# A change to a kernel

A Trainium2 kernel in Tile. Each change is traced through the code before it is run; then its result is given, and at the end why.

## The inputs

From the reference program:

~~~python
D_MODEL = 1024
BATCH = 1
SEQ = 2048
DEPTH = 1
DEC_BATCH = 8
DEC_SEQ = 1
PAST_LEN = 16384
PAGE_SIZE = 128
N_META = 16
POOL_WIDTH = D_MODEL // 2
POOL_WINDOWS = (2, 4, 8, 16)
POOL_GROUPS = len(POOL_WINDOWS)
POOL_GROUP_IN = POOL_WIDTH // POOL_GROUPS
POOL_GROUP_OUT = D_MODEL // POOL_GROUPS
POOL_HIST = max(POOL_WINDOWS) - 1
SSM_WIDTH = D_MODEL // 2
SSM_GROUP_CH = 16
SSM_GROUPS = SSM_WIDTH // SSM_GROUP_CH
SSM_STATE = 64
D_FF = 2816
CONV_W = 3
RMS_EPS = 1e-6
DT_MIN = 1e-3
DT_MAX = 1e-1
IN_COLS = POOL_WIDTH + SSM_WIDTH + 2 * D_MODEL
kernel_name = "hybrid_pool_s5_convffn_decode_step"
_first_inputs = setup_inputs
_narrow_inputs = setup_inputs
~~~

The reference program's inputs, by name, type and shape:

~~~text
x_prompt: float32 [1, 2048, 1024]
x_sample: float32 [8, 1, 1024]
state_pool: float32 [1, 8, 15, 512]
state_ssm_re: float32 [1, 8, 32, 64]
state_ssm_im: float32 [1, 8, 32, 64]
state_conv: float32 [1, 8, 2, 2816]
meta_tokens: float32 [16, 1024]
norm1_g: float32 [1, 1024]
w_in: float32 [1, 1024, 3072]
pool_w: float32 [1, 4, 128, 256]
pool_scale: float32 [1, 1024]
ssm_A_re: float32 [1, 32, 64]
ssm_A_im: float32 [1, 32, 64]
ssm_log_dt: float32 [1, 32]
ssm_B_re: float32 [1, 32, 64, 16]
ssm_B_im: float32 [1, 32, 64, 16]
ssm_C_re: float32 [1, 32, 16, 64]
ssm_C_im: float32 [1, 32, 16, 64]
ssm_D: float32 [1, 512]
w_glu: float32 [1, 512, 2048]
w_out: float32 [1, 1024, 1024]
norm2_g: float32 [1, 1024]
w_up: float32 [1, 1024, 5632]
conv_w: float32 [1, 3, 2816]
conv_b: float32 [1, 2816]
w_down: float32 [1, 2816, 1024]
norm_f_g: float32 [1024]
~~~

## The kernel

This version passes the check below. Parts that the changes do not touch are left out, as marked.

~~~python
import math
from contextlib import ExitStack
import concourse.bass as bass
import concourse.tile as tile
from concourse import mybir
from concourse.masks import make_identity
from concourse._compat import with_exitstack
F32 = mybir.dt.float32
F32R = mybir.dt.float32r
BF16 = mybir.dt.bfloat16
I32 = mybir.dt.int32
AF = mybir.ActivationFunctionType
ALU = mybir.AluOpType
MUL, ADD, SUB, MAX = ALU.mult, ALU.add, ALU.subtract, ALU.max
PSUM = bass.MemoryType.PSUM
DRAM = bass.MemoryType.DRAM
P = 128
D = 1024
KT = 8
DFF = 2816
NF = 22
NMETA = 16
NS = 8
EPS = 1e-6
G = 32
TC = 8
NCH = 258
UC = 16 + NCH
YC = 8 + NCH
MAGIC = 12582912.0
PIECES = [(0, 280), (280, 664), (664, 1048), (1048, 1432), (1432, 1816), (1816, 2072)]
PARTS = [(0, 1), (2, 3, 4, 5)]
SKIP = 14
NG = 2072 - SKIP
GP_PIECES = [(0, 266), (266, 650), (650, 1034), (1034, 1418), (1418, 1802), (1802, 2058)]
NH = 344
NSB = 3
NU = 2 * NH * NSB
NT = 1024
WIN = (2, 4, 8, 16)
def _bits(x, n):
    m, e = math.frexp(x)
    return math.ldexp(round(math.ldexp(m, n)), e - n)
# ... lines 44 to 50 left out
def hybrid_kernel(ctx, tc, x_prompt, x_sample, state_pool, state_re, state_im, state_conv, meta,
                  norm1_g, w_in, pool_w, pool_scale, A_re, A_im, log_dt, B_re, B_im, C_re, C_im,
                  ssm_D, w_glu, w_out, norm2_g, w_up, conv_w, conv_b, w_down, norm_f_g,
                  y_p, y_s, pool_p, re_p, im_p, conv_p, pool_s, re_s, im_s, conv_s,
                  dbg=None, stop=None):
    nc = tc.nc
    V, S, T, GP = nc.vector, nc.scalar, nc.tensor, nc.gpsimd
    dma, gdma = nc.sync.dma_start, nc.gpsimd.dma_start
    dbg = dbg or {}
    x_prompt, state_pool, state_conv = x_prompt[0], state_pool[0], state_conv[0]
    x_sample = x_sample.rearrange("b o d -> (b o) d")
    w_in, w_glu, w_out, w_up, w_down = w_in[0], w_glu[0], w_out[0], w_up[0], w_down[0]
    pool_w = pool_w[0]
    def pool(name, bufs=1, space=None, side=None):
        kw = dict(name=name, bufs=bufs)
        if space is not None:
            kw["space"] = space
        if side is not None:
            kw["side"] = side
        if space is not DRAM:
            kw["reuse_waits"] = "tile"
        return tc.tile_pool(**kw)
# ... lines 73 to 77 left out
    def bank(tag, name):
        return psum.tile([P, 512], F32, tag=tag, name=name, bufs=4)
    U1 = dram.tile([512, TC, UC], F32, name="U1")
    Y1 = dram.tile([512, TC, YC], F32, name="Y1")
    UP = dram.tile([512, 16 + 2064], F32, name="UP")
    PD = dram.tile([D, NG], F32, name="PD")
    GS = dram.tile([D, NG], F32, name="GS")
    TZ = dram.tile([G, P, P], F32, name="TZ")
    MG = [dram.tile([D, b - a], F32, name=f"MG{j}") for j, (a, b) in enumerate(GP_PIECES)]
    X2D = dram.tile([NG, D], F32, name="X2D")
    H2 = dram.tile([D, NU], F32, name="H2")
    SD = [dram.tile([DFF // 2, n, NT], F32, name=f"SD{i}") for i, n in enumerate((2, 2, 3))]
    ident = const.tile([P, P], F32, name="ident")
    make_identity(nc, ident)
    stT = const.tile([P, NS, 2, NF], F32, name="stT")
    colv = const.tile([P, 112], F32, name="colv")
    c_scale, c_cb, c_cw = 16, 24, 46
    warm = const.tile([P, 1], F32, name="warm")
    S.activation(warm, ident[:, 0:1], AF.Square)
    def col(i):
        return colv[:, i:i + 1]
    def split(raw, hi, lo, eng=None):
        S.copy(hi, raw)
        return (eng or V).tensor_tensor(lo, raw, hi.bitcast(F32), op=SUB)
    def load_w(srcs, name):
        raw = wpool.tile([P, 1024], F32, tag="raw", name=f"raw_{name}", bufs=2)
        hi = wpool.tile([P, 1024], F32R, tag="whi", name=f"whi_{name}", bufs=3)
        lo = wpool.tile([P, 1024], F32R, tag="wlo", name=f"wlo_{name}", bufs=3)
        n = 0
        for a, k, src in srcs:
            c = src.shape[-1]
            dst = raw[:, 0:k * (1024 // k)].rearrange("p (k c) -> p k c", k=k)[:, :, a:a + c]
            dma(dst, src)
        split(raw, hi, lo)
        return hi, lo
    def mm3(ps, wh, wl, xh, xl, start, stop):
        T.matmul(ps, wh, xh, start=start, stop=False)
        T.matmul(ps, wh, xl, start=False, stop=False)
        T.matmul(ps, wl, xh, start=False, stop=stop)
    def rest_parts(x, src, r):
        S.copy(x[:, :, 0:r], src)
        V.tensor_tensor(x[:, :, 32:32 + r], src, x[:, :, 0:r].bitcast(F32), op=SUB)
    def rest_products(ps, x, wh, wl, start, stop):
        if not stop:
            T.matmul(ps[0:64, :], x, wh, start=start, stop=False)
        T.matmul(ps[0:32, :], x[:, 0:32], wl, start=False, stop=False)
        if stop:
            T.matmul(ps[0:64, :], x, wh, start=False, stop=True)
    def rest_add(pl, x, ps, r, name):
        t = pl.tile([32, 512], F32, tag="rest", name=f"rest_{name}", bufs=1)[0:r]
        S.copy(t, ps[32:32 + r, :])
        V.tensor_tensor(x, ps[0:r, :], x, op=ADD)
        V.tensor_tensor(x, t, x, op=ADD)
    def rsqrt(pl, out, ss, n, name):
        v = pl.tile([P, 8], F32, tag="rs_v", name=f"rv_{name}", bufs=2)[:, :n]
        h = pl.tile([P, 8], F32, tag="rs_h", name=f"rh_{name}", bufs=2)[:, :n]
        t = pl.tile([P, 8], F32, tag="rs_t", name=f"rt_{name}", bufs=2)[:, :n]
        iy = pl.tile([P, 8], I32, tag="rs_i", name=f"ri_{name}", bufs=2)[:, :n]
# ... lines 136 to 144 left out
    def transpose_split(src, m, hi, lo, off, name):
        for q in range(2):
            ps = bank("B", f"ptr_{name}_{q}")
            v = ps.rearrange("p (k c) -> p k c", k=4)
            for k in range(4):
                kt = 4 * q + k
                T.transpose(v[:, k, 0:m], src[0:m, kt * P:(kt + 1) * P], ident[0:m, 0:m])
            dst = hi[:, 4 * q:4 * q + 4, off:off + m]
            S.copy(dst, v[:, :, 0:m])
            V.tensor_tensor(lo[:, 4 * q:4 * q + 4, off:off + m], v[:, :, 0:m], dst.bitcast(F32), op=SUB)
# ... lines 155 to 160 left out
    for j, (a, b) in enumerate(PIECES):
        hp = h0pool if j in PARTS[0] else h1pool
        hT.append((hp.tile([P, KT, b - a], F32R, name=f"hTh{j}"), hp.tile([P, KT, b - a], F32R, name=f"hTl{j}")))
    usp = evac.tile([P, 4, NS], F32, name="usp")
    ssum = evac.tile([P, 4, NS], F32, name="ssum")
    psamp = evac.tile([16, 512], F32, name="psamp")
    xctx = ExitStack()
    xpool = xctx.enter_context(pool("xpool", side="right"))
    g1B = xpool.tile([P, D], F32, name="g1B")
    def norm_piece(j):
# ... lines 171 to 179 left out
        ss = xpool.tile([P, 4], F32, tag="ss", name=f"ss_{j}", bufs=2)
        rs = xpool.tile([P, 4], F32, tag="rs", name=f"rs_{j}", bufs=2)
# ... lines 182 to 184 left out
        for i, (o, m, p0) in enumerate(tiles):
            xt = xpool.tile([P, D], F32, tag="xt", name=f"xt_{j}_{i}", bufs=4)
# ... lines 187 to 192 left out
            junk = xpool.tile([P, D], BF16, tag="junk", name=f"junk_{j}_{i}", bufs=1)
# ... lines 194 to 204 left out
    def proj(ps, w, j, skip=0):
        hi, lo = w
        xh, xl = hT[j]
        n = PIECES[j][1] - PIECES[j][0] - skip
        for kt in range(KT):
            mm3(ps[:, 0:n], hi[:, kt * P:(kt + 1) * P], lo[:, kt * P:(kt + 1) * P],
                xh[:, kt, skip:], xl[:, kt, skip:], kt == 0, kt == KT - 1)
    def w_in_tile(m, name):
        return load_w([(0, KT, w_in[:, m * P:(m + 1) * P].rearrange("(k p) c -> p k c", p=P))], name)
    def u_ssm(m, j, w):
# ... lines 215 to 218 left out
        us = evac.tile([P, TC * 50], F32, tag="ev", name=f"us_{m}_{j}", bufs=3)
# ... lines 220 to 235 left out
    def u_pool(m, j, w):
# ... lines 237 to 240 left out
        up = evac.tile([P, TC * 50], F32, tag="ev", name=f"up_{m}_{j}", bufs=3)
# ... lines 242 to 263 left out
    vrow = xpool.tile([P, P], F32, tag="sr", name="vrow", bufs=2)
    for r0, n, ap in ((0, 8, norm1_g), (8, 8, norm2_g), (16, 8, pool_scale), (24, NF, conv_b), (46, 3 * NF, conv_w)):
        src = ap.rearrange("o (k p) -> (o k) p", p=P) if ap is not conv_w else ap[0].rearrange("w (k p) -> (w k) p", p=P)
        dma(vrow[r0:r0 + n, 0:P], src)
    pt = bank("B", "pt_c")
# ... lines 269 to 282 left out
    for r0 in range(0, 352, P):
        n = min(P, 352 - r0)
        sr = xpool.tile([P, P], F32, tag="sr", name=f"sr_{r0}", bufs=2)
# ... lines 286 to 289 left out
    st = xpool.tile([120, 512], F32, name="st")
# ... lines 291 to 309 left out
    def pool_d(g, j):
# ... lines 311 to 314 left out
        ut = gpool.tile([P, 400], F32, tag="ut", name=f"ut_{g}_{j}_{len(hT)}", bufs=2)
# ... lines 316 to 318 left out
        while step < w:
            nxt = gpool.tile([P, 400], F32, tag=f"s{step % 3}", name=f"s_{g}_{j}_{step}", bufs=1)
# ... lines 321 to 324 left out
        d = gpool.tile([P, 384], F32, tag="d", name=f"d_{g}_{j}", bufs=1)
        dh = gpool.tile([P, 384], F32R, tag="dh", name=f"dh_{g}_{j}", bufs=2)
        dl = gpool.tile([P, 384], F32R, tag="dl", name=f"dl_{g}_{j}", bufs=2)
# ... lines 328 to 336 left out
    def gate_pool(g, part):
        pr = gpool.tile([P, 256], F32, tag="pwr", name=f"pwr_{g}_{part}", bufs=1)
        ph = gpool.tile([P, 256], F32R, tag="pwh", name=f"pwh_{g}_{part}", bufs=2)
        pl = gpool.tile([P, 256], F32R, tag="pwl", name=f"pwl_{g}_{part}", bufs=2)
# ... lines 341 to 343 left out
        for j in PARTS[part]:
# ... lines 345 to 347 left out
            for i in range(2):
# ... lines 349 to 353 left out
                sg = evac.tile([P, TC * 50], F32, tag="ev", name=f"sg_{m}_{j}", bufs=3)
# ... lines 355 to 359 left out
    def gate_ssm(m, part):
        w = w_in_tile(16 + m, f"gs{part}_{m}")
        for j in PARTS[part]:
# ... lines 363 to 367 left out
            sg = evac.tile([P, TC * 50], F32, tag="ev", name=f"gs_{m}_{j}", bufs=3)
# ... lines 369 to 373 left out
    X = sset.tile([P, G, 9], F32, name="X")
    Y = sset.tile([P, G, 9], F32, name="Y")
    X2 = sset.tile([P, G, 8], F32, name="X2")
    Y2 = sset.tile([P, G, 8], F32, name="Y2")
    TCt = sset.tile([P, G, 33], F32, name="TCt")
    TSt = sset.tile([P, G, 33], F32, name="TSt")
    R8 = sset.tile([P, G], F32, name="R8")
    HZ = sset.tile([P, 2 * P], F32, name="HZ")
    AH = sset.tile([P, 2 * P], F32, name="AH")
    DI = sset.tile([16, G, 16], F32, name="DI")
    FC = sset.tile([P, G], F32, name="FC")
    SM = sset.tile([P, NS, G], F32, name="SM")
    def ssm_setup():
        tctx = ExitStack()
        tp = tctx.enter_context(pool("tset", side="right"))
        H = 64
        def t32(name):
            return tp.tile([P, G], F32, name=name)
        arow = tp.tile([G, 256], F32, name="arow")
# ... lines 393 to 403 left out
        ei = tp.tile([P, G], I32, name="ei")
        def exp(out, x):
            V.tensor_scalar(x, x, 88.0, -87.0, op0=ALU.min, op1=MAX)
            V.tensor_scalar(ek, x, 1.0 / math.log(2.0), MAGIC, op0=MUL, op1=ADD)
            V.tensor_scalar(ek, ek, MAGIC, None, op0=SUB)
            V.scalar_tensor_tensor(er, ek, -LN2H, x, op0=MUL, op1=ADD)
            V.scalar_tensor_tensor(er, ek, -LN2L, er, op0=MUL, op1=ADD)
            V.tensor_scalar(ep, er, 1.0 / 5040, None, op0=MUL)
            for f in (720, 120, 24, 6, 2, 1):
                V.scalar_tensor_tensor(ep, ep, 1.0 / f, er, op0=ADD, op1=MUL)
            V.tensor_scalar(ek, ek, 127.0, 8388608.0, op0=ADD, op1=MUL)
            V.tensor_copy(ei, ek)
            V.scalar_tensor_tensor(out, ep, 1.0, ei.bitcast(F32), op0=ADD, op1=MUL)
        dt, th, mg = t32("dt"), t32("th"), t32("mg")
        exp(dt, ld)
        V.tensor_tensor(th, li, dt, op=MUL)
        V.tensor_tensor(er, lr, dt, op=MUL)
        ex = t32("ex")
        V.tensor_copy(ex, er)
        exp(mg, ex)
        R = tp.tile([P, G, 9], F32, name="R")
# ... lines 425 to 430 left out
        thr = tp.tile([P, G], F32R, name="thr")
# ... lines 432 to 435 left out
        def frac(x, tmp):
            V.tensor_scalar(tmp, x, MAGIC, None, op0=ADD)
            V.tensor_scalar(tmp, tmp, MAGIC, None, op0=SUB)
            V.tensor_tensor(x, x, tmp, op=SUB)
# ... lines 440 to 453 left out
        mul = tp.tile([P, 42], F32, name="mul")
# ... lines 455 to 460 left out
        hpi = tp.tile([P, 1], F32, name="hpi")
        GP.memset(hpi, math.pi / 2)
        for g0 in range(0, G, 8):
            gs = slice(g0, g0 + 8)
            ta = tp.tile([P, 8, 42], F32, tag="ta", name=f"ta_{g0}")
            tb = tp.tile([P, 8, 42], F32, tag="tb", name=f"tb_{g0}")
            td = tp.tile([P, 8, 42], F32, tag="td", name=f"td_{g0}")
# ... lines 468 to 503 left out
        cr = tp.tile([P, G, 8], F32, tag="ta", name="cr")
        ci = tp.tile([P, G, 8], F32, tag="tb", name="ci")
        ct = tp.tile([P, G, 8], F32, tag="td", name="ct")
# ... lines 507 to 518 left out
        xt_ = tp.tile([P, G, 9], F32, name="xt_")
# ... lines 520 to 523 left out
        hs = tp.tile([P, 2 * P], F32, name="hs")
        for c in range(2):
            rows = slice(c * P, (c + 1) * P)
            h = tp.tile([P, 256], F32, tag="h", name=f"h_{c}")
# ... lines 528 to 538 left out
        def bg(x):
            return x.rearrange("p (b g) -> p b g", b=NS)
# ... lines 541 to 543 left out
        dB = tp.tile([16, 512], F32, name="dB")
# ... lines 545 to 551 left out
        for _ in gate_ssm(m, 0):
            pass
    for g in range(4):
        for _ in gate_pool(g, 0):
# ... lines 556 to 558 left out
    BA = wk.tile([P, G, 16], F32, name="BA")
    BB = wk.tile([P, G, 16], F32, name="BB")
    CA = wk.tile([P, G, 16], F32, name="CA")
    CB = wk.tile([P, G, 16], F32, name="CB")
# ... lines 563 to 565 left out
    for dst, src in ((CA, C_re), (CB, C_im)):
        for q in range(4):
            cr_ = wk.tile([P, UC], F32, tag="u", name=f"crow_{dst.name}_{q}", bufs=3)[:, 0:P]
# ... lines 569 to 574 left out
    def wt(g, shape, tag, bufs=1):
        return wk.tile(shape, F32, tag=tag, name=f"{tag}_{g}", bufs=bufs)
    def outer(g, dst, ca, xa, cb, xb, n, op):
        t = wk.tile([P, 16, 9], F32, tag="t1", name=f"t1_{g}_{dst.name}", bufs=2)[:, :, 0:n]
        GP.tensor_tensor(dst, ca[:, g, :, None].to_broadcast([P, 16, n]), xa[:, None, :].to_broadcast([P, 16, n]), op=MUL)
        GP.tensor_tensor(t, cb[:, g, :, None].to_broadcast([P, 16, n]), xb[:, None, :].to_broadcast([P, 16, n]), op=MUL)
        GP.tensor_tensor(dst, dst, t, op=op)
    def ssm_matrices(g):
        e = wt(g, [P, 16, 9], "e", 3)
        f = wt(g, [P, 16, 8], "f", 2)
        outer(g, f, BA, X2[:, g, :], BB, Y2[:, g, :], 8, ADD)
        outer(g, e, CA, X[:, g, :], CB, Y[:, g, :], 9, ADD)
        held[g] = dict(e=e, f=f)
# ... lines 588 to 637 left out
        def turned(dst, x):
            V.tensor_tensor(dst[0:64], x[64:P], si[64:P], op=MUL)
            V.tensor_tensor(dst[64:P], x[0:64], si[0:64], op=MUL)
# ... lines 641 to 652 left out
    def ssm_outputs(g):
        h = held.pop(g)
        py = bank("B", f"pyo_{g}")
        T.matmul(py[:, 0:YC], h["tp"].rearrange("k p t -> k (p t)"), h["u"][:, 8:UC], start=True, stop=False)
        T.matmul(py[:, 0:YC], h["kc"].rearrange("k p t -> k (p t)"), h["gc"][:, 0:YC], start=False, stop=True)
        yo = wt(g, [P, YC], "yo", 2)
        S.copy(yo, py[:, 0:YC])
        nc.scalar.dma_start(Y1[16 * g:16 * g + 16].rearrange("p t c -> (p t) c"), yo)
    STAGES = (ssm_outputs, ssm_states, ssm_tables, ssm_turn, ssm_matrices)
    def ssm_step(i):
        for k, stage in enumerate(STAGES):
            g = i + k - (len(STAGES) - 1)
            if 0 <= g < G:
                stage(g)
    def gate_units():
        for g in range(4):
            yield from gate_pool(g, 1)
        for m in range(8):
            yield from gate_ssm(m, 1)
    n_units, n_steps, done = 64, G + len(STAGES) - 1, 0
    SSM_END = 56
# ... lines 674 to 684 left out
    fr = wk.tile([P, P], F32, tag="sst", name="fr", bufs=3)[0:G]
# ... lines 686 to 688 left out
    for c in range(2):
# ... lines 690 to 692 left out
        sm = wk.tile([P, P], F32, tag="sst", name=f"smo_{c}", bufs=3)
# ... lines 694 to 697 left out
    def col_tiles(j):
        a, b = GP_PIECES[j]
        out = [(0, 10, None)] if j == 0 else []
        o = 10 if j == 0 else 0
        while o < b - a:
            out.append((o, P, a + o - 10))
            o += P
        return out
# ... lines 706 to 709 left out
    z = [(zpool.tile([P, 4, b - a], F32R, name=f"zh{j}"), zpool.tile([P, 4, b - a], F32R, name=f"zl{j}"))
         for j, (a, b) in enumerate(GP_PIECES)]
    def z_piece(j):
# ... lines 713 to 717 left out
        for q in range(2):
            yt = zy.tile([P, 2, TC, 48], F32, tag="yt", name=f"yt_{j}_{q}", bufs=2)
# ... lines 720 to 722 left out
            zf = zy.tile([P, 2, 384], F32, tag="zf", name=f"zf_{j}_{q}", bufs=1 + (j > 1))
            if j == 0:
                yx = zy.tile([P, 2, 10], F32, tag="yx", name=f"yx_{q}", bufs=2)
# ... lines 726 to 734 left out
    def glu_w(i):
        return load_w([(0, 4, w_glu[:, i * P:(i + 1) * P].rearrange("(k p) c -> p k c", p=P)),
                       (P, 4, w_glu[:, D + i * P:D + (i + 1) * P].rearrange("(k p) c -> p k c", p=P))], f"glu{i}")
    def glu(i, w, js):
        wh, wl = w
        for j in js:
            a, b = GP_PIECES[j]
            n = b - a
            gt = zs.tile([P, 384], F32, tag="gt", name=f"gt_{i}_{j}", bufs=3)
            pt = zs.tile([P, 384], F32, tag="pt", name=f"pt_{i}_{j}", bufs=3)
# ... lines 745 to 753 left out
            sg = zs.tile([P, 384], F32, tag="sg", name=f"sgl_{i}_{j}", bufs=2)
            m = zs.tile([P, 384], F32, tag="mm", name=f"mm_{i}_{j}", bufs=2)
# ... lines 756 to 761 left out
    for i, _ in enumerate(units):
# ... lines 763 to 770 left out
    wo_ = [[wo.tile([P, KT, 512], F32R, name=f"wo{n}0") for n in "hl"]]
    wo.tile([P, 64], F32, name="wo_gap")
    wo_.append([wo.tile([P, KT, 512], F32R, name=f"wo{n}1") for n in "hl"])
    def w_out_tile(i):
        raw = zs.tile([P, D], F32, tag="raw", name=f"wor_{i}", bufs=2)
        dma(raw, w_out[i * P:(i + 1) * P, :])
        for h in range(2):
            split(raw[:, 512 * h:512 * (h + 1)], wo_[h][0][:, i, :], wo_[h][1][:, i, :])
    gw = [glu_w(0), glu_w(1)]
    for j in range(6):
# ... lines 781 to 791 left out
    fctx = ExitStack()
    upA = fctx.enter_context(pool("upA", side="right"))
    bctx = ExitStack()
    bpool = bctx.enter_context(pool("bpool", side="right"))
# ... lines 796 to 802 left out
    g2B = osc.tile([P, D], F32, name="g2B")
    begun, last_add = [], [None]
    me = osm.tile([P, KT, 64], F32R, name="me")
    V.memset(me.bitcast(F32), 0.0)
    def later(dst, src):
        with tc.issue_after(begun[0]):
            return dma(dst, src)
    def out_products(j):
        a, b = GP_PIECES[j]
        tiles = col_tiles(j)
        ss = osc.tile([P, 4], F32, tag="ss", name=f"oss_{j}", bufs=2)
        rs = osc.tile([P, 4], F32, tag="rs", name=f"ors_{j}", bufs=2)
# ... lines 815 to 817 left out
        for t, (o, r, p0) in enumerate(tiles):
            mt = osm.tile([P, KT, P], F32, tag="mt", name=f"mt_{j}_{t}", bufs=4)
            m = mt[:, :, 0:r]
            if p0 is None:
                begun.append(dma(m, MGv[j][:, :, o:o + r]).ins)
            else:
                later(m, MGv[j][:, :, o:o + r])
            if p0 is None:
                rest_parts(me, m, r)
            else:
                mh = osm.tile([P, KT, P], F32R, tag="mh", name=f"mh_{j}_{t}", bufs=2)
                ml = osm.tile([P, KT, P], F32R, tag="ml", name=f"ml_{j}_{t}", bufs=2)
                split(m, mh, ml)
            xt = osc.tile([P, D], F32, tag="x2", name=f"x2_{j}_{t}", bufs=4)
# ... lines 832 to 835 left out
                later(xt, x_prompt[p0:p0 + P, :])
            x2.append(xt)
            acc = [bank("A", f"po_{j}_{t}_{h}") for h in range(2)]
            if p0 is None:
                for h in range(2):
                    for k in range(KT):
                        rest_products(acc[h], me[:, k, :], wo_[h][0][:, k, :], wo_[h][1][:, k, :], k == 0, k == KT - 1)
                    rest_add(ost, xt[0:r, h * 512:(h + 1) * 512], acc[h], r, f"o{h}")
            else:
                for h in range(2):
                    for k in range(KT):
                        wH, wL = wo_[h][0][:, k, :], wo_[h][1][:, k, :]
                        T.matmul(acc[h], mh[:, k, :], wH, start=k == 0, stop=False)
                        T.matmul(acc[h], mh[:, k, :], wL, start=False, stop=False)
                        T.matmul(acc[h], ml[:, k, :], wH, start=False, stop=k == KT - 1)
                    c = slice(h * 512, (h + 1) * 512)
                    last_add[0] = V.tensor_tensor(xt[:, c], acc[h], xt[:, c], op=ADD)
            dma(X2D[a + o:a + o + r, :], xt[0:r])
            jk = osc.tile([P, D], BF16, tag="junk", name=f"ojk_{j}_{t}", bufs=1)
            S.activation(jk[0:r], xt[0:r], AF.Square, accum_out=ss[0:r, t:t + 1])
        return ss, rs, x2
    def out_norm(j, ss, rs, x2):
        a = GP_PIECES[j][0]
        tiles = col_tiles(j)
        if j == 0:
            later(g2B, norm2_g[0].partition_broadcast(P))
            zpad = ost.tile([P, KT, NU - NG], F32, name="zpad")
            GP.memset(zpad, 0.0)
            gdma(H2v[:, :, 0:NU - NG], zpad)
        rsqrt(osc, rs[:, 0:len(tiles)], ss[:, 0:len(tiles)], len(tiles), f"n2_{j}")
        for t, (o, r, p0) in enumerate(tiles):
            xs = ost.tile([P, D], F32, tag="xs", name=f"xs_{j}_{t}", bufs=1)
            V.scalar_tensor_tensor(xs[0:r], x2[t][0:r], rs[0:r, t:t + 1], g2B[0:r], op0=MUL, op1=MUL)
            ht = ost.tile([P, KT, P], F32, tag="ht", name=f"ht_{j}_{t}", bufs=2)
            for q in range(2):
                ps = bank("B", f"pn2_{j}_{t}_{q}")
                v = ps.rearrange("p (k c) -> p k c", k=4)
                for k in range(4):
                    T.transpose(v[:, k, 0:r], xs[0:r, (4 * q + k) * P:(4 * q + k + 1) * P], ident[0:r, 0:r])
                S.copy(ht[:, 4 * q:4 * q + 4, 0:r], v[:, :, 0:r])
            if p0 is None:
                parts = ((0, NS, NH), (NS, r, 6))
            else:
                m = min(max(336 - p0, 0), r)
                parts = ((0, m, p0 + 8), (m, r, p0 + m + 16))
            for i0, i1, c in parts:
                if i1 > i0:
                    dma(H2v[:, :, c:c + i1 - i0], ht[:, :, i0:i1])
    hist = upA.tile([P, 2, NF], F32, name="hist")
    gsamp = upA.tile([P, NS, NF], F32, name="gsamp")
    asamp = upA.tile([P, NF, NS], F32, name="asamp")
    def b_tiles(s):
        c0 = 2 * NH * s
        def bt(name):
            return bpool.tile([P, 4, NH], F32, tag="B", name=f"{name}_{s}", bufs=5)
        b11, b21, b12, b22, t = bt("b11"), bt("b21"), bt("b12"), bt("b22"), bt("bt")
        for dst, k0, c in ((b11, 0, c0), (b12, 0, c0 + NH), (b22, 4, c0 + NH), (b21, 4, c0)):
            dma(dst, H2v[:, k0:k0 + 4, c:c + NH])
        ops = {}
        made = []
        def sp(key, src):
            i = SLOTS[(7 * s + len(ops)) % 8]
            x = (xe if i == 7 else xc).tile([P, 2, 4, NH], F32R, tag=f"x{i}", name=f"x{key}_{s}", bufs=1)
            split(src, x[:, 0], x[:, 1], GP if s == 0 and key in (2, 5) else V)
            ops[key] = (x[:, 0], x[:, 1])
        GP.tensor_tensor(t, b12, b11, op=SUB)
        GP.tensor_tensor(b12, b22, b12, op=SUB)
        def make(key):
            if key in ops:
                return ops[key]
            if key == 6:
                made.append(V.tensor_tensor(b11, b22, t, op=SUB))
            if key == 4:
                GP.tensor_tensor(b11, b21, b11, op=SUB)
            sp(key, {1: b11, 6: b11, 7: b12, 5: t, 3: b22, 4: b11, 2: b21}[key])
            return ops[key]
        make.made = made
        return make
    def w_ops(s, f):
        r1 = upA.tile([P, KT, P], F32, tag="r", name=f"wr1_{s}_{f}", bufs=4)
        r2 = upA.tile([P, KT, P], F32, tag="r", name=f"wr2_{s}_{f}", bufs=4)
        later(r1, w_up[:, f * P:(f + 1) * P].rearrange("(k p) c -> p k c", p=P))
        later(r2, w_up[:, DFF + f * P:DFF + (f + 1) * P].rearrange("(k p) c -> p k c", p=P))
        ops = {}
        def sp(key, src):
            hi = fw.tile([P, 4, P], F32R, tag="wh", name=f"wh{key}_{s}_{f}", bufs=9)
            lo = fw.tile([P, 4, P], F32R, tag="wl", name=f"wl{key}_{s}_{f}", bufs=9)
            split(src, hi, lo)
            ops[key] = (hi, lo)
        def st(name):
            return upA.tile([P, 4, P], F32, tag=name, name=f"w{name}_{s}_{f}", bufs=2)
        a11, a12, a21, a22 = r1[:, 0:4, :], r1[:, 4:8, :], r2[:, 0:4, :], r2[:, 4:8, :]
        s2, s3, s4 = st("S2"), st("S3"), st("S4")
        GP.tensor_tensor(s3, a11, a21, op=SUB)
        s1 = a21
        GP.tensor_tensor(s1, a21, a22, op=ADD)
        GP.tensor_tensor(s2, s1, a11, op=SUB)
        GP.tensor_tensor(s4, a12, s2, op=SUB)
        srcs = {1: a11, 6: s2, 7: s3, 5: s1, 3: s4, 4: a22, 2: a12}
        def make(key):
            if key not in ops:
                sp(key, srcs[key])
            return ops[key]
        return make
    def ft(tag, name, bufs=1):
        return fs.tile([P, NH], F32, tag=tag, name=name, bufs=bufs)
    def up(s, f, X, W):
        n = 2 * NH
        nm = f"{s}_{f}"
        pr = {}
        for key in ORDER:
            p_ = psum.tile([P, 512], F32, tag="AB"[key % 2], name=f"pu{key}_{nm}", bufs=4)
            for k in range(4):
                mm3(p_[:, 0:NH], W[key][0][:, k, :], W[key][1][:, k, :], X[key][0][:, k, :], X[key][1][:, k, :], k == 0, k == 3)
            pr[key] = p_[:, 0:NH]
        g = fs.tile([P, n + 2], F32, tag="g", name=f"g_{nm}", bufs=2)
        v = fs.tile([P, n], F32, tag="v", name=f"v_{nm}", bufs=2)
        off = 0 if s == 0 else 2
        if s:
            GP.tensor_copy(g[:, 0:2], hist[:, :, f])
        s1, s16, t, s5 = ft("s1", f"s1_{nm}"), ft("s16", f"s16_{nm}"), ft("t", f"t_{nm}"), ft("s5", f"s5_{nm}")
        S.copy(s1, pr[1])
        V.tensor_tensor(g[:, off:off + NH], pr[2], s1, op=ADD)
        V.tensor_tensor(s16, pr[6], s1, op=ADD)
        S.copy(s5, pr[5])
        V.tensor_tensor(s1, pr[5], s16, op=ADD)
        V.tensor_tensor(g[:, off + NH:off + n], pr[3], s1, op=ADD)
        V.tensor_tensor(t, pr[7], s16, op=ADD)
        GP.tensor_tensor(v[:, NH:n], t, s5, op=ADD)
        V.tensor_tensor(v[:, 0:NH], pr[4], t, op=ADD)
        GP.tensor_copy(hist[:, :, f], g[:, off + n - 2:off + n])
        c = fs.tile([P, n], F32, tag="c", name=f"c_{nm}", bufs=2)
        if s == 0:
            S.copy(gsamp[:, :, f], g[:, NH:NH + 8])
            GP.tensor_copy(g[:, NH + 6:NH + 8], g[:, NH - 2:NH])
            def at(i):
                return bass.AP(tensor=g.tensor, offset=g.offset + 6 + i, ap=[list(g.ap[0]), [NH, 2], [1, NH - 8]])
            cv = c.rearrange("p (h c) -> p h c", h=2)[:, :, 8:]
        else:
            def at(i):
                return g[:, i:i + n]
            cv = c
        S.activation(cv, at(0), AF.Identity, scale=col(c_cw + f), bias=col(c_cb + f))
        V.scalar_tensor_tensor(cv, at(1), col(c_cw + NF + f), cv, op0=MUL, op1=ADD)
        V.scalar_tensor_tensor(cv, at(2), col(c_cw + 2 * NF + f), cv, op0=MUL, op1=ADD)
        if s == 0:
            cs = c[:, NH:NH + 8]
            V.tensor_scalar(cs, stT[:, :, 0, f], col(c_cw + f), col(c_cb + f), op0=MUL, op1=ADD)
            V.scalar_tensor_tensor(cs, stT[:, :, 1, f], col(c_cw + NF + f), cs, op0=MUL, op1=ADD)
            V.scalar_tensor_tensor(cs, gsamp[:, :, f], col(c_cw + 2 * NF + f), cs, op0=MUL, op1=ADD)
            V.memset(c[:, 0:8], 0.0)
        S.activation(c, c, AF.Gelu_apprx_tanh)
        GP.tensor_tensor(c, c, v, op=MUL)
        if s == 0:
            GP.tensor_copy(asamp[:, f, :], c[:, NH:NH + 8])
        inner.append(c)
        if f % 2 == 0:
            return
        ce, co = inner
        inner.clear()
        o = 8 if s == 0 else 0
        w = NH - o
        q0 = s * NH - 8 if s else 0
        rows = slice(f // 2 * P, (f // 2 + 1) * P)
        def put(i, x):
            GP.dma_start(SD[i][rows, :, q0:q0 + w], x[:, :, o:])
        ce, co = [x.rearrange("p (h c) -> p h c", h=2) for x in (ce, co)]
        e = fe.tile([P, 3, NH], F32, tag="e", name=f"e_{nm}", bufs=1)
        put(1, co)
        V.tensor_tensor(e[:, 0], ce[:, 1], co[:, 1], op=ADD)
        V.tensor_tensor(e[:, 1], e[:, 0], ce[:, 0], op=SUB)
        V.tensor_tensor(ce[:, 1], ce[:, 0], ce[:, 1], op=SUB)
        V.tensor_tensor(e[:, 2], co[:, 0], e[:, 1], op=SUB)
        put(0, ce)
        put(2, e)
    inner = []
    ORDER = (1, 2, 6, 5, 3, 7, 4)
    SLOTS = (0, 1, 2, 6, 3, 4, 5, 7)
    def sname(pl, tag, name):
        return pl.tile([P, 4, P], F32, tag=tag, name=name, bufs=2).rearrange("p a b -> p (a b)").bitcast(F32R)
    DPROD = {1: ((0, 0), ((0, 0),)), 2: ((1, 0), ((1, 0),)), 6: ((2, 1), ((1, 1), (0, 1), (0, 0))), 5: ((2, 0), ((0, 1), (0, 0))),
             3: ((2, 2), ((1, 1),)), 7: ((0, 1), ((1, 1), (0, 1))), 4: ((1, 1), ((1, 1), (0, 1), (0, 0), (1, 0)))}
    SIGNS = {6: (SUB, ADD), 5: (SUB,), 7: (SUB,), 4: (SUB, ADD, SUB)}
    def t_tile(key, kp, hi, lo, pl=None):
        raws = []
        for n, (kr, h) in enumerate(DPROD[key][1]):
            raw = (pl or dt).tile([P, 4, P] if pl else [P, 512], F32, tag="S3" if pl else "tr", name=f"tr_{key}_{kp}_{n}", bufs=2 if pl else 6)
            if pl:
                raw = raw.rearrange("p a b -> p (a b)")
            f = 2 * kp + kr
            dma(raw, w_down[f * P:(f + 1) * P, h * 512:(h + 1) * 512])
            raws.append(raw)
        for n, op in enumerate(SIGNS.get(key, ())):
            GP.tensor_tensor(raws[0], raws[0], raws[n + 1], op=op)
        split(raws[0], hi, lo)
        return hi, lo
    def s_tile(key, h, k0):
        i, part = DPROD[key][0]
        nm = f"{key}_{h}_{k0}"
        m = min(2, NF // 2 - k0)
        raw = upA.tile([P, KT, P], F32, tag="r", name=f"sr_{nm}", bufs=4).rearrange("p (k a) b -> p k (a b)", k=2)[:, 0:m]
        hi = dpre.tile([P, 2, 512], F32R, tag="hi", name=f"sh_{nm}", bufs=3)[:, 0:m]
        lo = dpre.tile([P, 2, 512], F32R, tag="lo", name=f"sl_{nm}", bufs=3)[:, 0:m]
        ins = dma(raw, SD[i][k0 * P:(k0 + m) * P, part, h * 512:(h + 1) * 512].rearrange("(k p) c -> p k c", p=P)).ins
        for k in range(m):
            split(raw[:, k], hi[:, k], lo[:, k])
        return hi, lo, ins
    for j in range(4):
        out_norm(j, *out_products(j))
    mk, mw = b_tiles(0), w_ops(0, 0)
    out_norm(4, *out_products(4))
    rest = out_products(5)
    octx.close()
    lctx = ExitStack()
    xc = lctx.enter_context(pool("xc"))
    with tc.high_priority(offset=120):
        for key in ORDER[:3]:
            mk(key)
    tc.add_manual_dep(last_add[0].ins, mk.made[0].ins.name,
                      mybir.DependencyInfo(mybir.DependencyClass.NoSync, mybir.DependencyReason.DATA),
                      reason="the next phase's first operands do not wait behind the last sum")
    pctx.close()
    fw = lctx.enter_context(pool("fw"))
    with tc.high_priority(offset=120):
        for key in ORDER[:3]:
            mw(key)
        mk(ORDER[3])
        mw(ORDER[3])
    out_norm(5, *rest)
    nctx.close()
    fs = lctx.enter_context(pool("fs"))
    xe = lctx.enter_context(pool("xe"))
    fe = lctx.enter_context(pool("fe"))
    for s in range(NSB):
        if s:
            mk = b_tiles(s)
        X = {}
        for f in range(NF):
            if s or f:
                mw = w_ops(s, f)
            W = {}
            for key in ORDER:
                if f == 0:
                    X[key] = mk(key)
                W[key] = mw(key)
            if s == NSB - 1 and f == 0:
                bctx.close()
                dpre = fctx.enter_context(pool("dpre", side="right"))
            if s == NSB - 1 and f == NF - 1:
                s_first = s_tile(1, 0, 0)
                t_first = [t_tile(1, 0, sname(upA, "S2", "th_0"), sname(upA, "S4", "tl_0"), upA),
                           t_tile(1, 1, sname(upA, "S2", "th_1"), sname(upA, "S4", "tl_1"), upA)]
            up(s, f, X, W)
    for q in range(2):
        pq = bank("B", f"pgs_{q}")
        T.transpose(pq[0:88, 0:P], gsamp[:, 4 * q:4 * q + 4, :].rearrange("p b f -> p (b f)"), ident)
        so = ft("s1", f"so_{q}")
        V.tensor_copy(so[0:88, 0:P], pq[0:88, 0:P])
        for i in range(4):
            dma(conv_s[0, 4 * q + i, 1, :].rearrange("(f p) -> f p", p=P), so[i * NF:(i + 1) * NF, 0:P])
    pq = bank("B", "pgp")
    T.transpose(pq[0:44, 0:P], hist.rearrange("p k f -> p (k f)"), ident)
    so = ft("s1", "sop")
    V.tensor_copy(so[0:44, 0:P], pq[0:44, 0:P])
    dma(conv_p[0, 0].rearrange("k (f p) -> (k f) p", p=P), so[0:44, 0:P])
    lctx.close()
    dctx = ExitStack()
    ds_ = dctx.enter_context(pool("ds"))
    dt = dctx.enter_context(pool("dt"))
    gfB = ds_.tile([P, D], F32, name="gfB")
    x1 = [ds_.tile([P, D], F32, name=f"x1_{q}") for q in range(8)]
    x2 = [ds_.tile([P, D], F32, name=f"x2_{q}") for q in range(8)]
    L, R = slice(0, 512), slice(512, D)
    ss = [[[ds_.tile([P, 5], F32, name=f"dss_{r}_{h}_{c}") for c in range(2)] for h in range(2)] for r in range(2)]
    for r in range(2):
        for h in range(2):
            for c in range(2):
                V.memset(ss[r][h][c], 1.0)
    def token_parts(r, q):
        out = []
        starts = (0, 336, 680, NT)
        first = ((0, 672, 1360), (336, 1016, 1704))[r]
        for s in range(NSB):
            a, b = max(q * P, starts[s]), min((q + 1) * P, starts[s + 1])
            if a < b:
                out.append((a - q * P, b - q * P, first[s] + a - starts[s]))
        return out
    def residual(dst, r, q, c):
        for a, b, p in token_parts(r, q):
            dma(dst[a:b], X2D[10 + p:10 + p + b - a, c])
    def half_sum(x, s):
        jk = ds_.tile([P, 512], BF16, tag="junk", name="djk", bufs=1)
        r = x.shape[0]
        S.activation(jk[0:r], x, AF.Square, accum_out=s)
    def last_norm(tiles, s0, s1, name, scaled=False):
        n = len(tiles)
        rs = ds_.tile([P, 5], F32, tag="rs", name=f"drs_{name}", bufs=2)
        V.tensor_tensor(s0, s0, s1, op=ADD)
        rsqrt(ds_, rs[:, 0:n], s0, n, f"nf_{name}")
        for j, (x, r, dst) in enumerate(tiles):
            if scaled and j % 2:
                S.activation(x[0:r], x[0:r], AF.Copy, scale=rs[0:r, j:j + 1])
            elif scaled:
                V.tensor_scalar(x[0:r], x[0:r], rs[0:r, j:j + 1], None, op0=MUL)
            else:
                V.scalar_tensor_tensor(x[0:r], x[0:r], rs[0:r, j:j + 1], gfB[0:r], op0=MUL, op1=MUL)
            for a, b, d in dst:
                dma(d, x[a:b])
    def outputs(r, q):
        return [(a, b, y_p[0, p:p + b - a, :]) for a, b, p in token_parts(r, q)]
    xs = ds_.tile([NS, D], F32, name="xsamp")
    se = ds_.tile([P, NF, 64], F32R, name="se")
    def samples_add(ae, cols, name):
        t = ds_.tile([32, 512], F32, tag="rest", name=f"rest_{name}", bufs=1)[0:NS]
        S.copy(t, ae[32:32 + NS, :])
        V.tensor_tensor(t, ae[0:NS, :], t, op=ADD)
        for c in cols:
            V.tensor_tensor(xs[:, c], t, xs[:, c], op=ADD)
    SAMPLES = {1: (0, (L, R)), 2: (1, (L,)), 5: (0, (R,)), 3: (1, (R,))}
    DORDER = (1, 2, 6, 5, 3, 7, 4)
    NP = NF // 2
    tops = {}
    def t_make(key, kp):
        if (key, kp) not in tops:
            tops[key, kp] = t_tile(key, kp, *[dt.tile([P, 512], F32R, tag=f"t{n}", name=f"t{n}_{key}_{kp}", bufs=13) for n in "hl"])
    def finish(key, h, j, acc):
        q = 4 * h + j
        a, b = x1[q], x2[q]
        if key == 1:
            S.copy(b[:, L], acc)
            V.tensor_tensor(a[:, L], acc, a[:, L], op=ADD)
        elif key == 2:
            V.tensor_tensor(a[:, L], acc, a[:, L], op=ADD)
            half_sum(a[:, L], ss[0][h][0][:, j:j + 1])
        elif key == 6:
            V.tensor_tensor(b[:, L], acc, b[:, L], op=ADD)
            GP.tensor_tensor(a[:, R], a[:, R], b[:, L], op=ADD)
        elif key == 5:
            V.tensor_tensor(a[:, R], acc, a[:, R], op=ADD)
            V.tensor_tensor(b[:, R], acc, b[:, R], op=ADD)
        elif key == 3:
            V.tensor_tensor(a[:, R], acc, a[:, R], op=ADD)
            half_sum(a[:, R], ss[0][h][1][:, j:j + 1])
        elif key == 7:
            V.tensor_tensor(b[:, L], acc, b[:, L], op=ADD)
            GP.tensor_tensor(b[:, R], b[:, R], b[:, L], op=ADD)
            half_sum(b[:, R], ss[1][h][1][:, j:j + 1])
            xr = ds_.tile([P, 512], F32, tag="xr", name=f"xr_{q}", bufs=2)
            residual(xr, 1, q, L)
            GP.tensor_tensor(b[:, L], b[:, L], xr, op=ADD)
            if h == 1:
                GP.tensor_tensor(b[:, R], b[:, R], gfB[:, R], op=MUL)
        else:
            V.tensor_tensor(b[:, L], b[:, L], acc, op=SUB)
            half_sum(b[:, L], ss[1][h][0][:, j:j + 1])
            if h == 1:
                GP.tensor_tensor(b[:, L], b[:, L], gfB[:, L], op=MUL)
    for k in range(2):
        tops[1, k] = t_first[k]
    for n, key in enumerate(DORDER):
        for h in range(2):
            acc = [bank("AB"[h], f"pd_{key}_{h}_{j}") for j in range(4)]
            last = (key, h) == (DORDER[-1], 1)
            ae = bank("B", f"pde_{key}") if h == 0 and key in SAMPLES else None
            ops = []
            for k0 in range(0, NP, 2):
                ks = range(k0, min(k0 + 2, NP))
                if h == 0:
                    for k in ks:
                        t_make(key, k)
                elif n + 1 < len(DORDER) and k0 % 4 == 0:
                    t_make(DORDER[n + 1], k0 // 2)
                    t_make(DORDER[n + 1], k0 // 2 + 1)
                sh, sl, ins = s_first if (key, h, k0) == (1, 0, 0) else s_tile(key, h, k0)
                for k in ks:
                    ops.append((k, sh[:, k - k0], sl[:, k - k0]))
                def products(j, k, xh, xl):
                    c = slice(j * P, (j + 1) * P)
                    th, tl = tops[key, k]
                    T.matmul(acc[j], xh[:, c], th, start=k == 0, stop=False)
                    T.matmul(acc[j], xh[:, c], tl, start=False, stop=False)
                    T.matmul(acc[j], xl[:, c], th, start=False, stop=k == NP - 1)
                if not (last and k0 >= NP - 3):
                    for o in ops:
                        for j in range(4):
                            products(j, *o)
                    if ae is not None:
                        if key != 1:
                            rests = [o[0] for o in ops]
                        else:
                            rests = (range(0, 4), range(4, 8), range(8, NP))[k0 // 2 - 3] if k0 > 4 else ()
                        for k in rests:
                            rest_products(ae, se[:, 2 * k + SAMPLES[key][0], :], *tops[key, k], k == 0, k == NP - 1)
                    ops = []
                if (key, h) == (1, 0):
                    if k0 == 0:
                        V.memset(se.bitcast(F32), 0.0)
                        rest_parts(se, asamp, NS)
                    with tc.issue_after(ins):
                        if k0 in (4, 6):
                            for q in range(2 * k0 - 8, 2 * k0 - 4):
                                residual(x1[q], 0, q, slice(0, D))
                        if k0 == 6:
                            dma(xs, X2D[0:NS, :])
                        if k0 == 8:
                            dma(gfB, norm_f_g.partition_broadcast(P))
                if (key, h) == (2, 0) and k0 in (4, 6, 8, 10):
                    with tc.issue_after(ins):
                        for q in range(k0 - 4, k0 - 2):
                            residual(x2[q][:, R], 1, q, R)
            for j in range(4):
                for o in ops:
                    products(j, *o)
                finish(key, h, j, acc[j])
            if ae is not None:
                samples_add(ae, SAMPLES[key][1], f"{key}")
            if key == 3:
                tiles = [(x1[4 * h + j], P, outputs(0, 4 * h + j)) for j in range(4)]
                if h == 0:
                    for c, cols in enumerate((L, R)):
                        half_sum(xs[:, cols], ss[0][0][c][0:NS, 4:5])
                    tiles.append((xs, NS, [(0, NS, y_s.rearrange("b o d -> (b o) d"))]))
                m = len(tiles)
                last_norm(tiles, ss[0][h][0][:, 0:m], ss[0][h][1][:, 0:m], f"0_{h}")
            if key == 4:
                tiles = [(x2[4 * h + j], P, outputs(1, 4 * h + j)) for j in range(4)]
                for j in range(0, 4, 4 - 2 * h):
                    e = slice(j, j + 4 - 2 * h)
                    last_norm(tiles[e], ss[1][h][0][:, e], ss[1][h][1][:, e], f"1_{h}_{j}", scaled=h == 1)
    dctx.close()
    fctx.close()
_INS = ['x_prompt', 'x_sample', 'state_pool', 'state_ssm_re', 'state_ssm_im', 'state_conv', 'meta_tokens',
        'norm1_g', 'w_in', 'pool_w', 'pool_scale', 'ssm_A_re', 'ssm_A_im', 'ssm_log_dt', 'ssm_B_re', 'ssm_B_im',
        'ssm_C_re', 'ssm_C_im', 'ssm_D', 'w_glu', 'w_out', 'norm2_g', 'w_up', 'conv_w', 'conv_b', 'w_down', 'norm_f_g']
_OUTS = [(1, 2048, 1024), (8, 1, 1024), (1, 1, 15, 512), (1, 1, 32, 64), (1, 1, 32, 64), (1, 1, 2, 2816),
         (1, 8, 15, 512), (1, 8, 32, 64), (1, 8, 32, 64), (1, 8, 2, 2816)]
def kernel(**inputs):
    import numpy as _np
    import concourse.bacc as _bacc
    import concourse.tile as _tile
    from concourse import mybir as _mybir
    from concourse.bass_utils import run_bass_kernel_spmd as _run
    nc = _bacc.Bacc("TRN2", target_bir_lowering=False, num_devices=1)
    arrays, args = {}, []
    for name in _INS:
        a = _np.ascontiguousarray(inputs[name])
        arrays[f"in_{name}_dram"] = a
        args.append(nc.dram_tensor(f"in_{name}_dram", a.shape, _mybir.dt.from_np(a.dtype), kind="ExternalInput").ap())
    for i, shape in enumerate(_OUTS):
        args.append(nc.dram_tensor(f"out_{i}_dram", shape, F32, kind="ExternalOutput").ap())
    with _tile.TileContext(nc, schedule_with_timeline_sim=True) as tc:
        hybrid_kernel(tc, *args)
    r = _run(nc, [arrays], core_ids=[0])
    return tuple(r.results[0][f"out_{i}_dram"] for i in range(len(_OUTS)))
~~~

## The check

Each version is built for the chip and then run in the instruction-level simulator with its race detector on. The run must end, and the outputs must be finite and agree with the reference within bounds. A version can fail by a data race, a semaphore race, a deadlock, NaN or inf, wrong values, a read of memory that it has not written, or a refusal by the build. The simulator fills memory that was never written with NaN and refuses most reads of bytes that still belong to an earlier tile. Tile gives a tile its slot at its first write; tiles of one tag take their slots in the order in which the code first writes them, while other ready work may be reordered; a deadlock over slots is found when the kernel is built. The race detector takes semaphore waits and drains, with what follows from them, as order. Queue order serves between TensorE's matmuls and transposes, except in the row-tile case below; on another engine it does not order a compute instruction's write after an earlier compute instruction's read, whatever the distance. It also counts as data races, when nothing orders them, two engines on one PSUM bank and 32-partition quadrant, reads included; two matmuls from different row tiles of one tiling mode into one bank and quadrant; and two Pool instructions in which different Q7 cores both read or both write the same 16 partitions, the cores being counted from each operand's start partition. A wait on an engine's compute instruction covers its earlier compute instructions. Most reads of SBUF or PSUM bytes last written under another tensor's name are refused, padding included.

## Change 1, to the kernel above

~~~diff
--- before.py
+++ after.py
@@ -1015,6 +1015,7 @@
         return pl.tile([P, 4, P], F32, tag=tag, name=name, bufs=2).rearrange("p a b -> p (a b)").bitcast(F32R)
     DPROD = {1: ((0, 0), ((0, 0),)), 2: ((1, 0), ((1, 0),)), 6: ((2, 1), ((1, 1), (0, 1), (0, 0))), 5: ((2, 0), ((0, 1), (0, 0))),
              3: ((2, 2), ((1, 1),)), 7: ((0, 1), ((1, 1), (0, 1))), 4: ((1, 1), ((1, 1), (0, 1), (0, 0), (1, 0)))}
+    t_last = [None]
     SIGNS = {6: (SUB, ADD), 5: (SUB,), 7: (SUB,), 4: (SUB, ADD, SUB)}
     def t_tile(key, kp, hi, lo, pl=None):
         raws = []
@@ -1023,7 +1024,7 @@
             if pl:
                 raw = raw.rearrange("p a b -> p (a b)")
             f = 2 * kp + kr
-            dma(raw, w_down[f * P:(f + 1) * P, h * 512:(h + 1) * 512])
+            t_last[0] = dma(raw, w_down[f * P:(f + 1) * P, h * 512:(h + 1) * 512]).ins
             raws.append(raw)
         for n, op in enumerate(SIGNS.get(key, ())):
             GP.tensor_tensor(raws[0], raws[0], raws[n + 1], op=op)
@@ -1100,8 +1101,17 @@
     dma(conv_p[0, 0].rearrange("k (f p) -> (k f) p", p=P), so[0:44, 0:P])
     lctx.close()
     dctx = ExitStack()
+    dt = dctx.enter_context(pool("dt"))
+    tops = {}
+    def t_make(key, kp):
+        if (key, kp) not in tops:
+            tops[key, kp] = t_tile(key, kp, *[dt.tile([P, 512], F32R, tag=f"t{n}", name=f"t{n}_{key}_{kp}", bufs=13) for n in "hl"],
+                                   upA if (key, kp) in ((1, 2), (1, 3)) else None)
+    for k in range(2):
+        tops[1, k] = t_first[k]
+    for k in range(2, 6):
+        t_make(1, k)
     ds_ = dctx.enter_context(pool("ds"))
-    dt = dctx.enter_context(pool("dt"))
     gfB = ds_.tile([P, D], F32, name="gfB")
     x1 = [ds_.tile([P, D], F32, name=f"x1_{q}") for q in range(8)]
     x2 = [ds_.tile([P, D], F32, name=f"x2_{q}") for q in range(8)]
@@ -1154,10 +1164,6 @@
     SAMPLES = {1: (0, (L, R)), 2: (1, (L,)), 5: (0, (R,)), 3: (1, (R,))}
     DORDER = (1, 2, 6, 5, 3, 7, 4)
     NP = NF // 2
-    tops = {}
-    def t_make(key, kp):
-        if (key, kp) not in tops:
-            tops[key, kp] = t_tile(key, kp, *[dt.tile([P, 512], F32R, tag=f"t{n}", name=f"t{n}_{key}_{kp}", bufs=13) for n in "hl"])
     def finish(key, h, j, acc):
         q = 4 * h + j
         a, b = x1[q], x2[q]
@@ -1190,8 +1196,6 @@
             half_sum(b[:, L], ss[1][h][0][:, j:j + 1])
             if h == 1:
                 GP.tensor_tensor(b[:, L], b[:, L], gfB[:, L], op=MUL)
-    for k in range(2):
-        tops[1, k] = t_first[k]
     for n, key in enumerate(DORDER):
         for h in range(2):
             acc = [bank("AB"[h], f"pd_{key}_{h}_{j}") for j in range(4)]
@@ -1231,13 +1235,14 @@
                     if k0 == 0:
                         V.memset(se.bitcast(F32), 0.0)
                         rest_parts(se, asamp, NS)
-                    with tc.issue_after(ins):
-                        if k0 in (4, 6):
-                            for q in range(2 * k0 - 8, 2 * k0 - 4):
+                if key == 1 and k0 in ((8, 10), (0, 2, 4))[h]:
+                    with tc.issue_after(t_last[0] if h == 0 else ins):
+                        if k0 in (8, 10, 2, 4):
+                            for q in range({8: 0, 10: 2, 2: 4, 4: 6}[k0], {8: 2, 10: 4, 2: 6, 4: 8}[k0]):
                                 residual(x1[q], 0, q, slice(0, D))
-                        if k0 == 6:
+                        if k0 == 8:
                             dma(xs, X2D[0:NS, :])
-                        if k0 == 8:
+                        if k0 == 0:
                             dma(gfB, norm_f_g.partition_broadcast(P))
                 if (key, h) == (2, 0) and k0 in (4, 6, 8, 10):
                     with tc.issue_after(ins):
~~~

### Trace

1. Hunks in order.
 - `t_last = [None]` is a new Python cell.
 - In `t_tile` the `w_down` load now stores its `.ins` in `t_last[0]`.
 - After `lctx.close()`, pool `dt` is entered before `ds`. `tops` and `t_make` are defined there, `tops[1, 0..1]` are set, and `t_make(1, 2..5)` runs. Kp 2 and 3 take their raw tile from `upA` tag `S3` (bufs 2); kp 4 and 5 take it from `dt` tag `tr` (bufs 6). Hi and lo use tags `th`, `tl` (bufs 13).
 - The old places of `dt`, `tops`, `t_make` and the `t_first` assignment are removed.
 - The loads of `x1`, `xs` and `gfB` move to other trips: (h 0, k0 8 and 10) and (h 1, k0 0, 2, 4). Their `issue_after` anchor is `t_last[0]` for h 0 and `ins` for h 1.

2. Python names. `t_tile` uses `(pl or dt)`. Its first calls, for `t_first`, pass `upA`, so `dt` is not looked up there. `dt` is bound in `hybrid_kernel` before `t_make(1, 4)`. `ssm_setup` assigns its own local `dt`, which is a separate scope. `t_make` does not use `NP` or `DORDER`. `dma(...).ins` is the form already used in `s_tile`. No name is read before it is bound.

3. Shapes for kp 2 and 3. The raw is `upA` `[P, 4, P]` F32, viewed by `raw.rearrange("p a b -> p (a b)")` as `[P, 512]`. `DPROD[1]` is `((0, 0), ((0, 0),))`, so there is one raw, kr 0 and h 0; f is 4 and 6, rows 512:640 and 768:896 of `w_down`, all below 2816. `SIGNS` has no key 1, so no GP subtraction runs. `split` writes a `[P, 512]` F32R hi with ScalarE and lo with VectorE, all in SBUF. That matches what `products` expects from `th, tl`.

4. Do the two extra `S3` tiles cycle over slots? The order of first writes in `S3` is s3(2,20), s3(2,21), tr_1_0, tr_1_1, tr_1_2, tr_1_3. tr_1_2 needs the slot of an earlier raw whose last readers are the `split` instructions of `t_tile(1, 0)`. Those write `S2` and `S4` slots held by s2 and s4 of f 20, whose last readers are the W splits of f 20, and `W[key] = mw(key)` for f 21 also precedes `t_first`. Nothing in that chain needs tr_1_2 or anything behind it on the sync queue. Both loads therefore get slots; the cost is waiting only.

5. Does anything overwrite `t_first`? Its hi and lo lie in `S2` and `S4`. The new tiles use `S3`, `tr`, `th`, `tl`. No later line allocates `S2` or `S4`. `upA` lives in `fctx`, which closes after `dctx`, so those bytes stay valid through key 1, h 1.

6. Pool placement. `dt` and `ds` are both entered in `dctx`, both on the default side, after `lctx.close()`. Their contents are unchanged: `dt` holds 2 x 13 x 2048 = 53248 bytes plus 6 x 2048 = 12288, and `ds` has the same tile list. The sum does not grow, since `S3` already existed at the same shape; only addresses swap. `reuse_waits` "tile" applies to both. The earliest `dt` writes now land on bytes of the closed `xc` pool. Could they wait on something behind them? The last users there are the products of `up`, all traced earlier, and none reads `tops`. The waits run backwards in program order only.

7. Slot counts in `th` and `tl`. Key 1 uses kp 2..10, nine tiles, as `tops[1, 0..1]` come from `upA`. At h 1, `t_make(2, 0..5)` makes tiles 10 to 15. Tile 14, (2, 4), is made at k0 8, and takes the slot of (1, 2), last read at h 1, k 2. Tile 15 takes that of (1, 3), last read at the same k0 2. Those matmuls are traced first. For `tr`, key 1 uses kp 4..10, seven tiles; the seventh waits for the split of kp 4. That also closes.

8. `tops` for key 1 inside the loop: k0 0, 2, 4 find kp 0..5 present. k0 6 makes 6 and 7, k0 8 makes 8 and 9, k0 10 makes 10. The rest ranges are 0..3 at k0 6, 4..7 at k0 8 and 8..10 at k0 10, each made by then. The `se` memset and `rest_parts(se, asamp, NS)` stay at (1, 0), k0 0, before the first `rest_products`.

9. The moved loads by trip. `k0 in ((8, 10), (0, 2, 4))[h]`:
 - h 0, k0 8: q 0, 1, and `xs`.
 - h 0, k0 10: q 2, 3. `range(0, 11, 2)` does reach 10.
 - h 1, k0 0: the dictionaries are skipped; `gfB` loads.
 - h 1, k0 2: q 4, 5.
 - h 1, k0 4: q 6, 7.

 All eight `x1` tiles and both others load exactly once. Every dictionary lookup has its key.

10. Is each written before its first read in program order? `finish(1, 0, j)` reads `x1[0..3]` after the k0 loop of h 0: loaded. `samples_add` for key 1 reads `xs` after the same loop: loaded at k0 8. `finish(1, 1, j)` reads `x1[4..7]` after h 1's loop: loaded at k0 2 and 4. `gfB` is first read in `last_norm` of key 3: loaded in key 1. Tile tracks the DMA-to-compute dependencies, so a completion wait exists for each. The `ss` memsets are untouched.

11. Can `issue_after` form a cycle? At h 0, k0 8 the anchor is the load of (1, 9), traced by `t_make` just before; at k0 10 it is that of (1, 10). At h 1 it is `ins` of the current `s_tile`. Every anchor is a sync DMA and precedes its followers. The anchors wait on `tr` splits, on `r` slots, and through the splits on `hi` and `lo` slots freed by earlier matmuls.

12. Does a PSUM wait close the loop? In h 1 the four `acc` tiles are tag `B` with bufs 4, while `ae` of key 1 is also `B`. The last of the four must wait for `samples_add`, which needs `xs`, anchored on (1, 9)'s load. That load needs no h 1 matmul. Key 2, h 0 takes the `A` banks after `finish(1, 0, j)`, which needs `x1[0..3]`, anchored on (1, 9) and (1, 10). At h 1, the `ins` at k0 4 may need matmuls of k0 0 and 2, which need B banks but not `x1[4..7]`. No cycle appears.

13. Removed order: the old anchors were `ins` of (1, 0) at k0 4, 6, 8. Those were NoSync queue placement only, not protection. The sources, `X2D` and `norm_f_g`, have `X2D` written long before under tracked dependencies, so no race arises.

14. Weighing. The riskiest new access is the `upA` `S3` reuse by tr_1_2 and tr_1_3, ahead of `ds` on the sync queue; it closes because their slots depend only on `t_first`'s splits. The arithmetic is unchanged. No fault was found, so a pass is forecast, with a little doubt left for slot scheduling that the build resolves.

Verdict before the run: it passes the check (chance of passing: 90 in 100).

### Result

The version passed the check.

## Why change 1 passed

A near version read memory that it had not written, or went out of bounds:

~~~text
RuntimeError: Attempt to read data for sbuf tensor xsamp_22303 (id: 3484) accessed memory that's potentially conflicting with
  - x2_2_18731 (line 898, id: 2853)
  - c_2_21_22200 (line 967, id: 3442)
~~~

From that version to this one:

~~~diff
--- before.py
+++ after.py
@@ -1241,6 +1241,7 @@
                             for q in range({8: 0, 10: 2, 2: 4, 4: 6}[k0], {8: 2, 10: 4, 2: 6, 4: 8}[k0]):
                                 residual(x1[q], 0, q, slice(0, D))
-                        else:
+                        if k0 == 8:
                             dma(xs, X2D[0:NS, :])
+                        if k0 == 0:
                             dma(gfB, norm_f_g.partition_broadcast(P))
                 if (key, h) == (2, 0) and k0 in (4, 6, 8, 10):
~~~

The easiest place to break is the rewritten load block in the key 1 loop. `samples_add(ae, SAMPLES[key][1], f"{key}")` runs after the k0 loop of key 1, h 0, and its last line reads `xs[:, c]`. So `xs` must be loaded in one of the h 0 trips that the new condition keeps, k0 8 or 10. `if k0 == 8: dma(xs, X2D[0:NS, :])` does that, and Tile then orders the read after the load.

The near version had `else:` there. Under `k0 in ((8, 10), (0, 2, 4))[h]`, the inner test `k0 in (8, 10, 2, 4)` fails only at h 1, k0 0, so both `xs` and `gfB` were loaded there. For `gfB` that is early enough, since `last_norm` first reads it in key 3. For `xs` it comes after key 1's sum. The message says so: the read of `xsamp_22303` finds bytes still belonging to `x2_2_18731` and `c_2_21_22200`, tiles of closed phases, because nothing had written `xs`. The reading instruction is not named; it is likely that sum.

The deciding rule, that for most reads a tile's bytes must be written under its own name before the first read in program order, comes from the check and the message. The kernel before the change loaded `xs` at (1, 0), k0 6. The pass is a simulator result; no chip run is shown.

The trace in hindsight. The forecast was right. Step 10 decided it: "`samples_add` for key 1 reads `xs` after the same loop: loaded at k0 8".
Step 12 has two false statements. It says `ins` at h 1, k0 4 "may need matmuls of k0 0 and 2"; with `r` at bufs 4 it takes the slot of h 0, k0 8, whose split needs a `hi` slot (bufs 3) freed by h 0, k0 2. It says the fourth B bank waits for `samples_add`, "which needs `xs`"; the readers of `ae` are the copy and the first sum, neither of which touches `xs`.
Step 6 guessed which closed pool lies under `dt`. Step 14 ranked the `S3` reuse above the `xs` load. The pass settles the slot scheduling doubt for the build.

To carry over. When loads move between trips of a loop whose condition depends on two indices, list for each tile the exact trip that loads it and compare it with the tile's first reader, including readers placed after the inner loop.
